# Hybrid transformer layer with linear attention, window pooling and routed experts

A Trainium2 kernel in Tile, and a series of changes to it. Each change is traced through the code, then its result is given.

The kernel projects 1024 modulated tokens through split-precision matmuls, mixes them by a gated linear recurrence and by window means of four sizes, projects back, and applies two-of-32 expert routing. `box_sums` accumulates window matrices and negative count diagonals in one PSUM bank per half, and `box_means` scales the result by reciprocal counts into `pcol`. The expert stage walks `units`, each a block of one or two experts, with the block `merged` added to one of them: Pool gathers rows of `h2_d`, the tensor engine transposes and multiplies them, and weights stream through a ring of 4 KiB-per-partition tiles called `slabs`. Rows beyond the fixed capacities go through `merged` and through a dynamic `tc.For_i` loop that reads `tab_d`. Semaphores and slot waits come from the framework's dependency tracking, with some engines held to the written order by `tc.manual_schedule`.

## The inputs

The reference program's inputs, by name, type and shape:

~~~text
x: float32 [1, 1024, 1024]
c: float32 [1, 1024]
ctx: float32 [1, 256, 1024]
c_ctx: float32 [1024]
w_ada: float32 [1, 1024, 6144]
b_ada: float32 [1, 6144]
norm1_g: float32 [1, 1024]
w_in: float32 [1, 1024, 2080]
w_decay: float32 [1, 2, 16, 256]
b_decay: float32 [1, 2, 256]
gla_norm_g: float32 [1, 128]
w_pool: float32 [1, 4, 128, 128]
pool_scale: float32 [1, 512]
w_out: float32 [1, 1024, 1024]
norm2_g: float32 [1, 1024]
w_router_group: float32 [1, 1024, 4]
w_router_expert: float32 [1, 1024, 32]
w_expert_in: float32 [1, 32, 1024, 512]
w_expert_out: float32 [1, 32, 256, 1024]
final_norm_g: float32 [1024]
~~~

## The kernel

This version passes the check below. Parts that the changes do not touch are left out, as marked.

~~~python
from contextlib import ExitStack
import concourse.bass as bass
import concourse.tile as tile
from concourse import mybir
from concourse.bass import ds
from concourse._compat import with_exitstack
F32 = mybir.dt.float32
F32R = mybir.dt.float32r
BF = mybir.dt.bfloat16
I32 = mybir.dt.int32
U32 = mybir.dt.uint32
AF = mybir.ActivationFunctionType
OP = mybir.AluOpType
AX = mybir.AxisListType
PSUM = bass.MemoryType.PSUM
DRAM = bass.MemoryType.DRAM
P = 128
D = 1024
NT = 8
NCT = 2
H = 4
E = 32
EPS = 1e-6
NX = 28
NS = 6
ND = E - NS
NP, NA, NQ, NG = NS // 2, 4, 5, 5
C_X = NS
C_A = C_X + NA
C_B = C_A + NA
C_C = C_B + NQ
C_S = C_C + NQ
C_D = C_S + NG
C_Y = C_D + 2
U_A, U_C, U_S, U_D = NP, NP + NA, NP + NA + NQ, NP + NA + NQ + NG
U_Y = U_D + 2
CAPS = [64] * NS + [32] * 5 + [48] * 5 + [64] * 5 + [80] + [96] * 3 + [112] * 2 + [128] * 3 + [P + 32, P + 64]
PLACES = [*range(NS), *range(NS, NS + 4), *range(NS + 15, NS + 19), *range(NS + 5, NS + 10),
          *range(NS + 14, NS + 9, -1), *range(NS + 19, E), NS + 4]
ORDER = [0, 1, 2, 13, 3, 14, 7, 15, 4, 8, 17, 18, 5, 9, 12, 10, 16, 6, 11]
NDB = 2
N_W1 = 2
N_W2 = 3
NXB = 3
BIG = 1.0e6
PSUM_X2 = (0, 3, 5, 7)
O_ID, O_MF, O_MB, O_CF, O_CB, O_DM, O_LE = (128 * j for j in range(7))
O_IND = 896
O_S2 = 898
O_TRI = 900
O_IO = 1028
O_I8 = 1156
O_TOK = 1164
O_RK = 1165
O_CP = O_RK + E
O_X = O_CP + E
O_TH = O_X + NX
O_TL = O_TH + NT
O_BX = O_TL + 1
WINDOWS = (2, 4, 8, 16)
BOX_AT = ((0, 768), (1, 640), (1, 0), (0, 0))
BOX_REACH = ((0, 1), (1, 1), (2, 2), (4, 4))
BOX_C = ((0, 1, 1, 1, 1, 1, 1, 1), (0, 1, 1, 1, 1, 1, 1, 2), (0, 1, 2, 2, 2, 2, 3, 4), (0, 1, 2, 3, 4, 5, 6, 7))
BOX_C0 = (0, 2, 5, 10)
N_CST = O_BX + 5 * 1024
def constants():
    import numpy as np
    s = np.arange(P)[:, None]
    t = np.arange(P)[None, :]
    c = np.zeros((P, N_CST), np.float32)
    half = P // 2
    c[:, O_ID:O_ID + P] = s == t
    c[:, O_MF:O_MF + P] = ((s <= t).astype(np.float32) - (s < half)) / 16.0
    c[:, O_MB:O_MB + P] = ((s >= t).astype(np.float32) - (s >= half)) / 16.0
    c[:, O_CF:O_CF + P] = (s > t) / 16.0
    c[:, O_CB:O_CB + P] = (s < t) / 16.0
    c[:, O_DM:O_DM + P] = 1.0 + (s == t)
    c[:, O_LE:O_LE + P] = s <= t
    c[:, O_IO:O_IO + P] = t
    c[:, O_TRI:O_TRI + P] = s < t
    c[:half, O_IND] = 1.0 / 16.0
    c[half:, O_IND + 1] = 1.0 / 16.0
    for j in range(4):
        c[32 * j, O_S2] = 1.0
        c[32 * j + 1, O_S2 + 1] = 1.0
    c[:, O_I8:O_I8 + 8] = np.arange(8)[None, :] - 1000.0
    c[:, O_TOK] = np.arange(P) + 1.0
    c[:, O_RK:O_RK + E] = PLACES
    c[:, O_CP:O_CP + E] = [CAPS[r] for r in PLACES]
    c[:, O_X:O_X + NX] = np.arange(NX)[None, :]
    c[:, O_TH:O_TH + NT] = 4 * np.arange(NT)[None, :] + s // 32
    c[:, O_TL] = np.arange(P) % 32
    inv = np.zeros((4, 16, 64), np.float32)
    row, col = np.arange(P) // 64, np.arange(P) % 64
    for g, w in enumerate(WINDOWS):
        lo = w // 2
        down, up = BOX_REACH[g]
        near = np.arange(-down, up + 1)
        if g == 3:
            near = near[[0, 2, 3, 4, 5, 8]]
        for n, d in enumerate(near):
            dr = row[:, None] - row[None, :] - 2 * d
            dc = col[:, None] - col[None, :]
            o = O_BX + BOX_AT[g][0] * 1024 + BOX_AT[g][1] + n * P
            c[:, o:o + P] = (-lo <= dr) & (dr < w - lo) & (-lo <= dc) & (dc < w - lo)
        hi = w - 1 - lo
        cnt = []
        for n in (16, 64):
            i = np.arange(n)
            cnt.append(np.clip(i + hi + 1, 0, n) - np.clip(i - lo, 0, n))
        inv[g] = 1.0 / (cnt[0][:, None] * cnt[1][None, :]).astype(np.float32)
        for i, n in enumerate(BOX_C[g]):
            o = O_BX + 2048 + (BOX_C0[g] + n) * P
            c[:, o:o + P] = -np.diag((cnt[0][2 * i:2 * i + 2, None] * cnt[1][None, :]).reshape(P))
    return c, inv.reshape(4, 1024)
def row_bcast(ap_row, n, parts=P):
    return bass.AP(tensor=ap_row.tensor, offset=ap_row.offset, ap=[[0, parts], [1, n]])
@with_exitstack
def hybrid_layer(ctx, tc, x, c, ctx_in, c_ctx, w_ada, b_ada, norm1_g, w_in, w_decay, b_decay, gla_norm_g,
# ... lines 120 to 131 left out
    const = ctx.enter_context(tc.tile_pool(name="const", bufs=1))
    dram = ctx.enter_context(tc.tile_pool(name="scratch", bufs=1, space=DRAM))
    kvb_d = [dram.tile([P, 1280], F32, name=f"kvb_d{i}") for i in range(NT)]
    g_d = [dram.tile([P, 512], F32, name=f"g_d{i}") for i in range(NT)]
    mod_d = dram.tile([4096], F32, name="mod_d")
    h2_d = dram.tile([D, D], F32, name="h2_d")
    x2_d = dram.tile([D, D], F32, name="x2_d")
    tab_d = dram.tile([P, NX, 4], I32, name="tab_d")
    ident = const.tile([P, P], F32, name="ident")
    mhalf = const.tile([P, 8], F32, name="mhalf")
    early = ctx.enter_context(tc.tile_pool(name="early", bufs=1, side="right"))
    cs = early.tile([P, D], F32, name="cs")
# ... lines 144 to 149 left out
    rowp = phr.enter_context(tc.tile_pool(name="rowp", bufs=1, side="right"))
    xp = phx.enter_context(tc.tile_pool(name="xp", bufs=4, side="right"))
    cc = xp.tile([16, P], F32, name="cc", bufs=1)
    vec = xp.tile([28, P], F32, name="vec", bufs=1)
    cT = rowp.tile([P, 8, 32], F32, name="cT")
    Acol = rowp.tile([P, 2, 8], F32, name="Acol")
    Scol = rowp.tile([P, 2, 8], F32, name="Scol")
    vcol = early.tile([P, 28], F32, name="vcol")
    n1col, pscol, shcol, sccol = vcol[:, 0:8], vcol[:, 8:12], vcol[:, 12:20], vcol[:, 20:28]
    ones_r = early.tile([P, 32], F32, name="ones_r")
    ccol = early.tile([P, 8], F32, name="ccol")
    gp.memset(ones_r, 1.0)
    sel2 = rowp.tile([P, 2], F32, name="sel2")
    gnb = rowp.tile([P, P], F32, name="gnb")
# ... lines 164 to 170 left out
    def rms_rstd(dst, ss, n, width):
        ve.tensor_scalar(dst, ss, 1.0 / width, EPS, op0=OP.mult, op1=OP.add)
        gp.tensor_tensor(dst, dst, mhalf[:, :n], OP.pow)
    def split(hi, lo, src, en=ve):
        sc.activation(hi, src, AF.Copy)
        en.tensor_tensor(lo, src, hi.bitcast(F32), OP.subtract)
    ps = ctx.enter_context(tc.tile_pool(name="ps", bufs=1, space=PSUM))
    turn = {}
    def bank(*banks):
        turn[banks] = (turn.get(banks, -1) + 1) % len(banks)
        b = banks[turn[banks]]
        return ps.tile([P, 512], F32, name=f"bank{b}", tag=f"bank{b}")
    def row_vec(pool, name, src):
        t = pool.tile([8, P], F32, name=name)
        sy.dma_start(t, src.rearrange("(k n) -> k n", n=P))
        return t
    def spread(dst, vec, k0):
        for j in range(4):
            te.matmul(dst[:, j * P:(j + 1) * P], lhsT=ident[0:8, k0 + j:k0 + j + 1].to_broadcast([8, P]), rhs=vec,
                      start=True, stop=True)
    mixp = ExitStack()
    mp = mixp.enter_context(tc.tile_pool(name="mixp", bufs=1))
    pparts = [mp.tile([P, 2, 2, NT, P], F32R, name=f"mix{j}", tag=f"mix{j}") for j in range(2)]
    mixs, pcol = {}, []
    def mix_half(j):
        mixs[j] = mp.tile([P, 4, 8, P], F32, name=f"mix{j}", tag=f"mix{j}")
        return mixs[j]
    def mix(i):
        return mixs[i // 4][:, i % 4]
    ph1 = ExitStack()
    main = ph1.enter_context(tc.tile_pool(name="main", bufs=1))
    wst = main
    hall = main.tile([P, 8, 1280], F32, name="hall")
    def load_split(pool, cols, tag, kper=2, w=w_in, bufs=4, en=ve):
        n = sum(b - a for a, b in cols)
        his, los = [None] * 8, [None] * 8
        def step(kk):
            raw = wst.tile([P, 1024], F32, name="wraw", tag="wraw", bufs=2)[:, 0:kper * n]
# ... lines 209 to 214 left out
            hi = pool.tile([P, kper, n], F32R, name=tag + "h", tag=tag + "h", bufs=bufs)
            lo = pool.tile([P, kper, n], F32R, name=tag + "l", tag=tag + "l", bufs=bufs)
# ... lines 217 to 221 left out
    def tile_split(i, en=ve):
        hh = wst.tile([P, 8, P], F32R, name="hh", bufs=2)
        hl = wst.tile([P, 8, P], F32R, name="hl", bufs=2)
        split(hh, hl, hall[:, :, i * P:(i + 1) * P], en)
        return hh, hl
    def tokproj(dst, hs, w, ks=range(8), ends=(0, 7)):
        (ah, al), (bh, bl) = ([[t[:, k] for k in range(8)] if not isinstance(t, list) else t for t in h] for h in (hs, w))
        for k in ks:
            te.matmul(dst, lhsT=ah[k], rhs=bh[k], start=(k == ends[0]), stop=False)
            te.matmul(dst, lhsT=ah[k], rhs=bl[k], start=False, stop=False)
            te.matmul(dst, lhsT=al[k], rhs=bh[k], start=False, stop=(k == ends[1]))
    arow = [None]
    def ada_bias(bg, g):
        arow[0] = bg
        ve.memset(bg, 0.0)
        sy.dma_start(bg[0:P:32, :], b_ada[D * g:D * (g + 1)].rearrange("(j n) -> j n", n=256))
    def ada_sum(acc, g, k):
        if k == 0:
            ada_bias(rowp.tile([P, 256], F32, name="bg"), g)
        wt = rowp.tile([P, D], F32, name="wat", bufs=3)
# ... lines 242 to 254 left out
    with tc.tile_pool(name="pp", bufs=2) as pp, \
# ... lines 256 to 258 left out
        def x_load(i):
            xs = xts[i] = xp.tile([P, D], F32, name="xs")
            sy.dma_start(xs, x[i * P:(i + 1) * P] if i < NT else ctx_in[(i - NT) * P:(i - NT + 1) * P])
        rs, sums_ = {}, {}
        def x_sq(i):
            junk = xp.tile([P, D], BF, name="junk", bufs=1)
            ss = xp.tile([P, 1], F32, name="ss")
            sc.activation(junk, xts[i], AF.Square, accum_out=ss)
            rs[i] = xp.tile([P, 1], F32, name="rstd")
            sums_[i] = ss
        def x_rs(i):
            rms_rstd(rs[i], sums_[i], 1, float(D))
        def x_scale(i):
            ve.tensor_scalar(xts[i], xts[i], rs[i], None, op0=OP.mult)
# ... lines 273 to 285 left out
        def cols_load(kp):
            raw = wraw[kp] = wst.tile([P, 2, 512], F32, name="wraw", tag="wraw", bufs=2)
            sy.dma_start(raw, w_in[kp * 256:(kp + 1) * 256, 1568:2080].rearrange("(k p) n -> p k n", p=P))
            wa[kp] = []
            for kk in range(2):
                for s in range(2):
                    n = 4 * kp + 2 * kk + s
                    t = (rowp.tile([P, D], F32, name="wat", bufs=3) if n % 7 < 3 else
                         xp.tile([P, D], F32, name="wa", bufs=4)).rearrange("p (k n) -> p k n", n=256)
# ... lines 295 to 298 left out
        def ada_cols(kp):
# ... lines 300 to 305 left out
            r = ada[kp] = xp.tile([P, 512], F32, name="adar", bufs=2)
# ... lines 307 to 317 left out
        def wp_split(kp, en=gp):
            hi = pp.tile([P, 2, 512], F32R, name="wph", bufs=4)
            lo = pp.tile([P, 2, 512], F32R, name="wpl", bufs=4)
            split(hi, lo, wraw[kp], en)
            for j in range(2):
                wph[2 * kp + j] = hi[:, j]
                wpl[2 * kp + j] = lo[:, j]
        def affine(en, k, lo, hi, t):
            part = hall[:, k, lo:hi]
            if en is sc:
                sc.activation(part, part, AF.Identity, scale=Acol[:, t, k:k + 1], bias=Scol[:, t, k:k + 1])
            else:
                en.tensor_scalar(part, part, Acol[:, t, k:k + 1], Scol[:, t, k:k + 1], op0=OP.mult, op1=OP.add)
        ph_ = {}
        def prep(half, k, en=None):
            if en is not None:
                affine(en, k, half * 512, half * 512 + 512, 0)
            hh = pp.tile([P, 512], F32R, name="phh", bufs=4)
            hl = pp.tile([P, 512], F32R, name="phl", bufs=4)
            split(hh, hl, hall[:, k, half * 512:(half + 1) * 512])
            ph_[half, k] = hh, hl
        def pool_mm(acc, half, k, js):
            hh, hl = ph_[half, k]
            for j in js:
                ts = slice(j * P, (j + 1) * P)
                te.matmul(acc[j], lhsT=hh[:, ts], rhs=wph[k], start=(k == 0), stop=False)
                te.matmul(acc[j], lhsT=hh[:, ts], rhs=wpl[k], start=False, stop=False)
            for j in js:
                te.matmul(acc[j], lhsT=hl[:, j * P:(j + 1) * P], rhs=wph[k], start=False, stop=(k == 7))
        def pool_out(acc, half, js):
            for j in js:
                i = 4 * half + j
                for m in range(2):
                    src = acc[j][:, m * 256:(m + 1) * 256].rearrange("p (g c) -> p g c", g=2)
                    split(pparts[m][:, :, 0, i], pparts[m][:, :, 1, i], src)
# ... lines 353 to 422 left out
        racc = pp.tile([P, D], F32, name="racc", bufs=1)
        def row_step():
            ada_sum(racc, 2, next(rows_))
# ... lines 426 to 471 left out
        gpool = phg.enter_context(tc.tile_pool(name="gp", bufs=2, side="right"))
# ... lines 473 to 488 left out
    def box_sums(g, box):
        down, up = BOX_REACH[g]
        tab, at = BOX_AT[g]
        accs = []
        for half in range(2):
            acc = bank(2, 3, 6, 7)
            accs.append(acc)
            todo = []
            for s in range(4 * half, 4 * half + 4):
                n = BOX_C0[g] + BOX_C[g][s]
                todo.append((s, box[2 + n // 8][:, n % 8 * P:(n % 8 + 1) * P], s, s))
            for s in range(NT):
                lo, hi = max(s - down, 4 * half), min(s + up, 4 * half + 3)
                if lo > hi:
                    continue
                near = lo - s + down
                if g == 3 and near:
                    near = 1 if hi - s < up else 6 - (hi - lo + 1)
                o = at + near * P
                todo.append((s, box[tab][:, o:o + (hi - lo + 1) * P], lo, hi))
            for n, (s, rhs, lo, hi) in enumerate(todo):
                dst = acc[:, (lo - 4 * half) * P:(hi + 1 - 4 * half) * P]
                for j in range(2):
                    te.matmul(dst, lhsT=pparts[g // 2][:, g % 2, j, s], rhs=rhs, start=(n + j == 0),
                              stop=(n == len(todo) - 1 and j == 1))
        return accs
    def box_means(g, accs):
        inv = kvw.tile([P, D], F32, name="inv")
        gp.dma_start(inv, row_bcast(inv_d[g], D))
        for half in range(2):
            ts = slice(half * 512, (half + 1) * 512)
            ve.tensor_tensor(pcol[g][:, ts], accs[half], inv[:, ts], OP.mult)
    phw = ExitStack()
    kvw = phw.enter_context(tc.tile_pool(name="kvw", bufs=1))
    box = []
    for j in range(5):
        t = wst.tile([P, D], F32, name="wraw", tag="wraw", bufs=2)
        sy.dma_start(t, cst_d[:, O_BX + j * D:O_BX + (j + 1) * D])
        box.append(kvw.tile([P, D], F32R, name=f"wv{'lh'[j // 4]}", tag=f"wv{'lh'[j // 4]}", bufs=4))
        sc.activation(box[j], t, AF.Copy)
    wdec = kvw.tile([P, H, 2, 64], F32R, name="wdec")
    wdec_in = gpool.tile([P, 512], F32, name="gs").rearrange("p (h d k) -> p h d k", h=H, d=2)
# ... lines 531 to 536 left out
    sc.activation(wdec, wdec_in, AF.Copy)
    for lo, hi in ((64, 96), (96, P)):
        ve.tensor_tensor(wdec[lo:hi], wdec_in[lo:hi], wdec[lo:hi].bitcast(F32), OP.subtract)
    sc.activation(wdec[64:65], wdec_in[64:65], AF.Copy)
    ada_acc = kvw.tile([P, D], F32, name="wvh", tag="wvh", bufs=4)
# ... lines 542 to 544 left out
    for i in range(NT):
# ... lines 546 to 548 left out
        gs = (gpool.tile([P, 512], F32, name="gs") if i < NT - 1 else
              wst.tile([P, D], F32, name="wraw", tag="wraw", bufs=2)[:, 0:512])
# ... lines 551 to 573 left out
    sd = ctx.enter_context(tc.tile_pool(name="sd", bufs=1, side="right"))
    St = sd.tile([P, 2, H, P], F32, name="St")
    dS = sd.tile([P, NT + NCT, H, P], F32, name="dS")
    phs = ExitStack()
    smain = phs.enter_context(tc.tile_pool(name="smain", bufs=1, side="right"))
    aexts = [smain.tile([P, P], F32R, name=f"aext{j}") for j in range(2)]
# ... lines 580 to 582 left out
    sums = smain.tile([P, O_DM - O_MF], F32R, name="sums")
    mask_f, mask_b, ctx_f, ctx_b = (sums[:, o - O_MF:o - O_MF + P] for o in (O_MF, O_MB, O_CF, O_CB))
    wpg = smain.tile([P, 4, P], F32, name="wpg")
    rows = smain.tile([24, P], F32, name="rows")
    sy.dma_start(wpg, w_pool[0].rearrange("g c d -> c g d"))
    X = smain.tile([P, NT + NCT, 3, H], F32, name="X")
    def hview(ap):
        return ap.rearrange("p (h r d) -> p h r d", h=H, r=2)
    def dir_bcast(ap):
        return ap.rearrange("p (h d) -> p h d", h=H)[:, :, None, :].to_broadcast([P, H, 2, 64])
# ... lines 593 to 602 left out
    with tc.tile_pool(name="kv", bufs=2) as kv:
        raw = kv.tile([P, O_DM - O_MF], F32, name="t1")
# ... lines 605 to 609 left out
        def k_proj(n, ks):
            if ks[0] == 0:
                st[n] = dict(hs=tile_split(order[n]), pk=bank(2, 3))
            tokproj(st[n]["pk"][:, 0:288], st[n]["hs"], wka, ks)
        def v_proj(n, ks):
            if ks[0] == 0:
                st[n]["pv"] = bank(6, 4)
            tokproj(st[n]["pv"], st[n]["hs"], wv, ks)
        def decay_in(n):
            s = st[n]
            kvb = s["kvb"] = kv.tile([P, 1280], F32, name="kvb")
# ... lines 621 to 625 left out
        def decay_T(n):
            s = st[n]
            aext = aexts[n % 2]
            pa = bank(1)
            te.transpose(pa[:, 0:P], aext.bitcast(F32), ident)
            aT = s["aT"] = kv.tile([P, P], F32R, name="aT")
            ve.tensor_copy(aT, pa[:, 0:P])
        def decay(n):
# ... lines 634 to 636 left out
            t1 = s["t1"] = kv.tile([P, 512], F32, name="t1")
            la = s["la"] = kv.tile([P, 512], F32, name="la", bufs=1)
# ... lines 639 to 642 left out
            s["ls"] = [kv.tile([P, 512], F32R, name=name, bufs=1) for name in ("lah", "lal")]
# ... lines 644 to 680 left out
        def q_proj(i):
            hs = tile_split(i, ve)
            pq = bank(2, 3)
            tokproj(pq[:, 0:256], hs, wq)
            sc.activation(hall[:, i, D:], pq[:, 0:256], AF.Copy, scale=0.125)
        def v_out(n):
            s = st[n]
            sc.activation(s["kvb"][:, 768:1280], s["pv"], AF.Copy)
            if order[n] < NT:
                sy.dma_start(kvb_d[order[n]], s["kvb"])
        def step(n, prev):
            state(n)
            return state_step(0, n, order[n], prev, n == 9) if n else prev
        gacc = dS[:, 6:8].rearrange("p i h e -> p (i h e)")
        def ada_step(g, k):
            wt = wst.tile([P, D], F32, name="wraw", tag="wraw", bufs=2)
# ... lines 697 to 701 left out
            if k == 7:
                ada_bias(wst.tile([P, D], F32, name="wraw", tag="wraw", bufs=2)[:, 0:256], g)
# ... lines 704 to 744 left out
    wop = ph1.enter_context(tc.tile_pool(name="wop", bufs=1))
# ... lines 746 to 750 left out
    rc = rp.enter_context(tc.tile_pool(name="rc", bufs=1))
    wr = rc.tile([P, 8, 36], F32, name="wr")
    sy.dma_start(wr[:, :, 0:4], w_rg[0].rearrange("(k p) n -> p k n", p=P))
    sy.dma_start(wr[:, :, 4:36], w_re[0].rearrange("(k p) n -> p k n", p=P))
    tri = rc.tile([P, P], BF, name="tri")
    ones = rc.tile([P, P], BF, name="ones")
    gp.dma_start(tri, cst_d[:, O_TRI:O_TRI + P])
    gp.memset(ones, 1.0)
    csl = rc.tile([P, O_BX - O_IO], F32, name="csl")
# ... lines 760 to 762 left out
    bias = rc.tile([P, 36], F32, name="bias")
    lga = rc.tile([P, NT, 36], F32, name="lga")
    ss0 = rc.tile([P, NT], F32, name="ss0")
    def logit_part(src, *banks):
        pt = bank(*banks)
        for j in range(4):
            te.transpose(pt[:, j * P:(j + 1) * P], src[:, j * P:(j + 1) * P], ident)
        return pt
    def logit_mm(b, xT):
        pl = bank(3)[:, 0:36]
        for j in range(4):
            te.matmul(pl, lhsT=xT[:, j], rhs=wr[:, 4 * b + j], start=(j == 0), stop=(j == 3))
        return pl
    def out_proj(i, w):
        hh = wst.tile([P, 8, P], F32R, name="hh", bufs=2)
        hl = wst.tile([P, 8, P], F32R, name="hl", bufs=2)
        src = mix(i)
        sc.activation(hh, src, AF.Copy)
        (gp if i and w is not wo else ve).tensor_tensor(hl, src, hh.bitcast(F32), OP.subtract)
        return bank(2) if w is wo else bank(0, 2), (hh, hl)
    with tc.tile_pool(name="qp", bufs=2) as qp:
        wbs = qp.tile([P, 36], F32, name="wbs", bufs=1)
        onef = qp.tile([P, P], F32, name="onef", bufs=1)
        gp.memset(onef, 1.0)
        def pool_mix(half):
            po = [bank(*((0, 1, 7, 2), (0, 1, 7, 3))[half]) for g in range(4)]
            for g in range(4):
                te.matmul(po[g], lhsT=wpg[:, g], rhs=pcol[g][:, half * 512:(half + 1) * 512], start=True, stop=True)
            for g in range(4):
                sc.activation(mixs[half][:, :, 4 + g], po[g].rearrange("p (i n) -> p i n", i=4), AF.Copy,
                              scale=pscol[:, g:g + 1])
        def router_cols():
            pt = bank(6, 4, 5)
            te.transpose(pt[:, 0:24], rows, ident[:24, :24])
            col = qp.tile([P, 24], F32, name="col", bufs=1)
            ve.tensor_copy(col, pt[:, 0:24])
            ve.scalar_tensor_tensor(col[:, 8:16], col[:, 8:16], 1.0, col[:, 16:24], op0=OP.add, op1=OP.mult)
            wb = qp.tile([P, 8, 36], F32, name="wb", bufs=1)
# ... lines 801 to 803 left out
        def router_bias():
            pb = bank(6, 4, 5)
            te.matmul(pb[:, 0:36], lhsT=onef, rhs=wbs, start=True, stop=True)
            ve.tensor_copy(bias, pb[:, 0:36])
        at = {}
        tb = [(6, 4)]
        def qk_rows(i):
# ... lines 811 to 813 left out
            vb = qp.tile([P, 256], F32, name="vb", bufs=3)
            sy.dma_start(vb, kvb_d[i][:, D:])
            s["v"] = [kvb[:, 768:896], kvb[:, 896:1024], vb[:, 0:P], vb[:, P:]]
            s["g"] = qp.tile([P, 512], F32, name="gs2")
            sy.dma_start(s["g"], g_d[i])
            kb = s["kb"] = qp.tile([P, 512], F32, name="kb")
# ... lines 820 to 824 left out
        def qk_T(i):
            s = at[i]
            s["q"] = qp.tile([P, 512], F32, name="qbT", bufs=3)
            s["k"] = qp.tile([P, 512], F32, name="kbT")
# ... lines 829 to 836 left out
        def scores(i):
# ... lines 838 to 843 left out
            am = s["a"] = qp.tile([P, H, P], F32, name="am", bufs=1)
# ... lines 845 to 847 left out
        def mix_heads(i):
# ... lines 849 to 854 left out
            og = s["o"] = qp.tile([P, H, P], F32, name="og", bufs=1)
            sc.activation(og.rearrange("p h t -> p (h t)"), po, AF.Square)
            ss = qp.tile([P, H], F32, name="oss")
# ... lines 858 to 861 left out
        def mix_out(i):
            pt = bank(*tb[0])
            for h in range(H):
                te.transpose(pt[:, h * P:(h + 1) * P], at[i]["o"][:, h], ident)
            sc.activation(mix(i)[:, 0:4], pt.rearrange("p (h t) -> p h t", h=H), AF.Copy)
        early0 = {}
        def out0_pool(i):
            if i < 2:
                hs = [wst.tile([P, 8, P], F32R, name=name, bufs=2) for name in ("hh", "hl")]
                ph = [h[:, 4:8] for h in hs]
            else:
                hs = None
                pl = wst.tile([P, 8, P], F32R, name="wraw", tag="wraw", bufs=2)
# ... lines 875 to 879 left out
        def out0(i):
            ts_ = slice(i * P, (i + 1) * P)
            xr = qp.tile([P, 512], F32, name="xr")
            sy.dma_start(xr, x[ts_, 0:512])
            if i in early0:
                po, hs = early0[i]
                if hs is None:
                    hs = [wst.tile([P, 8, P], F32R, name=name, bufs=2) for name in ("hh", "hl")]
# ... lines 888 to 892 left out
            x2 = at[i]["x2"] = qp.tile([P, 512], F32, name="x2h")
# ... lines 894 to 897 left out
        def logit0(i):
            pt = logit_part(at[i]["x2"], *tb[0])
            xT = qp.tile([P, 4, P], F32, name="xT")
            sc.activation(xT, pt.rearrange("p (j t) -> p j t", j=4), AF.Copy)
            at[i]["xT"] = xT
        def logit0_mm(i):
            sc.activation(lga[:, i], logit_mm(0, at[i]["xT"]), AF.Copy)
        with tc.manual_schedule(engines={mybir.EngineType.PE}):
# ... lines 906 to 912 left out
            for n in range(NT + 6):
# ... lines 914 to 922 left out
                if n == 6:
                    sc.dma_start(shm, row_bcast(mod_d[D:2 * D], D))
                    sc.dma_start(scm, row_bcast(mod_d[2 * D:3 * D], D))
                    for b in range(2):
                        ns = slice(b * 512, (b + 1) * 512)
                        n2b = qp.tile([P, 512], F32, name="xr")
# ... lines 929 to 937 left out
    late = ctx.enter_context(tc.tile_pool(name="late", bufs=1, side="right"))
    idx = late.tile([P, E], I32, name="idx")
    wtab = late.tile([P, U_Y + 1], F32, name="wtab")
    idx_x = late.tile([P, NX], I32, name="idx_x")
    wtab_x = late.tile([P, NX], F32, name="wtab_x")
    eid_x = late.tile([P, NX], I32, name="eid_x")
    nxm = late.tile([P, 1], I32, name="nxm")
    one = late
    w1p = ctx.enter_context(tc.tile_pool(name="w1p", bufs=1, side="right"))
    ohall = one.tile([P, NT, 2, E], BF, name="ohall")
    ohb = one.tile([P, NT, E], BF, name="ohb")
    wgt = one.tile([P, NT, 2], F32, name="wgt")
    posall = one.tile([P, NT, 2], F32, name="posall")
    tok = one.tile([P, NT], F32, name="tok")
    rst = one.tile([P, NT], F32, name="rst")
# ... lines 953 to 955 left out
    op = ph2.enter_context(tc.tile_pool(name="op", bufs=2))
    rt = ph2.enter_context(tc.tile_pool(name="rt", bufs=1))
    x2b = [op.tile([P, D], F32, name=f"x2b{j}", bufs=1) for j in range(3)]
    tsum, wsum = (bank(b)[:, 0:3 * E] for b in (7, 5))
    iota_b = one.tile([P, P], BF, name="iota_b")
    gp.tensor_copy(iota_b, iota)
    tot = one.tile([P, E], BF, name="tot")
    def first(t, val, top, n):
        for i in range(val.shape[1]):
            ve.scalar_tensor_tensor(t[:, i], val[:, i], top[:, i], i8[:, 0:n], op0=OP.is_ge, op1=OP.mult)
    def route(a, b):
        m = b - a
        rs = slice(a, b)
        def tl(name, *shape):
            return rt.tile([P, m, *shape], F32, name=name, tag=f"{name}{b // NT}")
# ... lines 971 to 974 left out
        G = tl("G", 4)
# ... lines 976 to 993 left out
        O = tl("O", 2, 8)
# ... lines 995 to 1028 left out
    def stage(r, other=iter(())):
        for done in r:
            next(other, None)
            if done:
                return
    def total(a):
        t = rt.tile([P, E], F32, name="tot_f")
        ve.tensor_reduce(t, ohb[:, 0:a].rearrange("p i e -> p e i"), AX.X, OP.add)
        sc.activation(tot, t, AF.Copy)
# ... lines 1038 to 1048 left out
    def place(a, b, pc, S):
        m = b - a
        rs = slice(a, b)
        jk = rt.tile([P, m, 2, E], F32, name="jk", tag="jk")
# ... lines 1053 to 1060 left out
    def places_of(a, b):
        return rt.tile([P, b - a, 2, P], BF, name="S", tag=f"S{b // NT}")
    def values(a, b):
        V = rt.tile([P, b - a, 2, 6, E], BF, name="V", tag=f"V{b // NT}")
        for i in range(a, b):
            sc.activation(V[:, i - a, :, 0], ohall[:, i], AF.Copy, scale=tokh[:, i:i + 1])
        sc.activation(V[:, :, :, 1], ohall[:, a:b], AF.Copy, scale=tokl)
        sc.activation(V[:, :, :, 2], ohall[:, a:b], AF.Copy)
        return V
    def weights(a, b, V, en=gp):
        rest = rt.tile([P, b - a, 2], F32, name="rest", tag="rest")
        part = rt.tile([P, b - a, 2, 3], BF, name="part", tag="part")
# ... lines 1073 to 1080 left out
    def finish_idx(ix, tokens):
        ve.tensor_scalar(ix, tokens, BIG, None, op0=OP.add)
    def tables(dst, V, S, k0, k1, start=True, stop=True, e0=0):
        m = S.shape[1]
        for i in range(m):
            for ch in range(2):
                te.matmul(dst.rearrange("p (a e) -> p a e", e=E - e0), lhsT=S[:, i, ch], rhs=V[:, i, ch, k0:k1, e0:],
                          start=(start and i + ch == 0), stop=(stop and i == m - 1 and ch == 1))
    wo2, wo2_steps = load_split(wop, [(512, 1024)], "wo", w=w_out)
    def slab(pool, tag, bufs=1):
        return pool.tile([P, D], F32, name=tag, tag=tag, bufs=bufs)
    sds = [dS[:, 2 * j:2 * j + 2].rearrange("p i h e -> p (i h e)") for j in range(5)]
    slabs = [sds[4], St.rearrange("p a h e -> p (a h e)"), sds[0], hslab[3], sds[1], *hslab[4:6], sds[2], *hslab[6:8],
             sds[3], *hslab[8:10], cs]
    slabs += [slab(w1p, f"wx{j}") for j in range(N_W1)] + [slab(wst, "wraw", 2) for j in range(2)]
    slabs += [mix(j).rearrange("p k n -> p (k n)") for j in range(NT)]
    slabs += [slab(wst, "hl", 2) for j in range(2)]
    ring = [0]
    def next_slab():
        ring[0] += 1
        return slabs[(ring[0] - 1) % len(slabs)]
    def wslab(src):
        t = next_slab()
        for h in range(2):
            half = src[h * P:(h + 1) * P] if src.shape[0] > P else src[:, h * 512:(h + 1) * 512]
            sy.dma_start(t[:, h * 512:(h + 1) * 512], half)
        return t
    def expert_slab(e, j):
        src = w_e_in if j < 4 else w_e_out
        src = src[e] if isinstance(e, int) else src[ds(e, 1), :, :].rearrange("a k n -> (a k) n")
        n = 256 if j < 4 else P
        return wslab(src[(j % 4) * n:(j % 4 + 1) * n])
    po1, x1, h1 = {}, {}, {}
    def out1_in(i):
        ts_ = slice(i * P, (i + 1) * P)
        xr = x1[i] = op.tile([P, 512], F32, name="xr", bufs=3)
        sy.dma_start(xr, x[ts_, 512:1024])
        sy.dma_start(x2b[i % 3][:, 0:512], x2_d[ts_, 0:512])
        po1[i], h1[i] = out_proj(i, wo2)
    def out1_x2(i):
        x2 = x1[i]
        junk = x2b[i % 3][:, 512:]
        ve.tensor_tensor(junk, po1[i], gta[:, 512:], OP.mult)
        ve.tensor_tensor(x2, junk, x2, OP.add)
        sy.dma_start(x2_d[i * P:(i + 1) * P, 512:], x2)
        sc.activation(junk, x2, AF.Square, accum_out=rst[:, i:i + 1])
    def out1_rstd(i):
        ss = rst[:, i:i + 1]
        ve.tensor_tensor(ss, ss, ss0[:, i:i + 1], OP.add)
        rms_rstd(ss, ss, 1, float(D))
    def out1_bias(i):
        ve.scalar_tensor_tensor(lga[:, i], lga[:, i], rst[:, i:i + 1], bias, op0=OP.mult, op1=OP.add)
# ... lines 1133 to 1143 left out
    def logit1(i):
        pt = logit_part(x1[i], 6, 4)
        xT = x1[i, "T"] = op.tile([P, 4, P], F32, name="xT", bufs=1)
        sc.activation(xT, pt.rearrange("p (j t) -> p j t", j=4), AF.Copy)
    def logit1_mm(i):
        pl = logit_mm(1, x1[i, "T"])
        ve.scalar_tensor_tensor(lga[:, i], pl, rst[:, i:i + 1], lga[:, i], op0=OP.mult, op1=OP.add)
    with tc.manual_schedule(engines={mybir.EngineType.PE, mybir.EngineType.DVE}):
# ... lines 1152 to 1155 left out
        for n in range(NT):
# ... lines 1157 to 1181 left out
            if n == 5:
                SA = places_of(0, 3)
# ... lines 1184 to 1186 left out
                VA = values(0, 3)
# ... lines 1188 to 1197 left out
        SB = places_of(3, 6)
        VB = values(3, 6)
# ... lines 1200 to 1204 left out
        tab = rt.tile([P, 3, E], F32, name="tab_ab")
# ... lines 1206 to 1214 left out
        VC = values(6, 8)
        t1, t2 = (rt.tile([P, NS], F32, name=f"tab_{j}") for j in range(2))
        ve.scalar_tensor_tensor(t1, tab[:, 0, ND:], 32.0, tab[:, 1, ND:], op0=OP.mult, op1=OP.add)
        ve.scalar_tensor_tensor(t2, tab[:, 2, ND:], -BIG, t1, op0=OP.mult, op1=OP.add)
        SC = places_of(6, 8)
# ... lines 1220 to 1227 left out
        tfin = one.tile([P, 2, E], F32, name="tfin")
# ... lines 1229 to 1232 left out
        cnt = one.tile([P, E], F32, name="cnt")
# ... lines 1234 to 1239 left out
        tab = rt.tile([P, 3, E], F32, name="tab_ab")
# ... lines 1241 to 1245 left out
    mo = ph3.enter_context(tc.tile_pool(name="mo", bufs=2))
    slabs += [slab(wop, tag, 4) for tag in ("woh", "wol") for j in range(4)]
    gtm = mo.tile([P, D], F32, name="gtm", bufs=1)
# ... lines 1249 to 1253 left out
    rank = one.tile([E, 1], F32, name="rank")
    M = one.tile([E, E], F32, name="M")
    here = one.tile([P, 1], F32, name="here")
    eid = one.tile([1, E], I32, name="eid")
    def expert_order():
        key = one.tile([E, E], F32, name="key")
        t = one.tile([E, E], F32, name="key_t")
        col = one.tile([E, 1], F32, name="key_c")
# ... lines 1262 to 1268 left out
    def order_tables():
# ... lines 1270 to 1275 left out
        tT = mo.tile([E, 2, P], F32, name="tT", bufs=1)
# ... lines 1277 to 1292 left out
    def excess(dst, src):
        ve.tensor_scalar(dst, src, 0.0, None, op0=OP.is_gt)
        for j in range(1, 8):
            if j % 4 == 0:
                yield
            ve.scalar_tensor_tensor(dst, src, float(P * j), dst, op0=OP.is_gt, op1=OP.add)
    def extra_blocks():
        ones_e = one.tile([E, P], F32, name="ones_e")
        gp.memset(ones_e, 1.0)
        zer = one.tile([P, E], F32, name="zer")
        gp.memset(zer, 0.0)
        dg = one.tile([E, 3, E], F32, name="dg")
        cap = one.tile([E, 1], F32, name="cap")
# ... lines 1306 to 1313 left out
        er = one.tile([P, 3, E], F32, name="er")
        ve.tensor_copy(er[:, 0:2], pt[:, 0:2 * E].rearrange("p (a e) -> p a e", a=2))
        over = one.tile([P, E], F32, name="over")
        nx = one.tile([P, E], F32, name="nx")
# ... lines 1318 to 1332 left out
        obt = mo.tile([P, NT * 2, E], BF, name="obt", tag="tT", bufs=1)
        oh = ohall.rearrange("p i c e -> p (i c) e")
        pr = one.tile([P, 3, NT * 2], F32, name="pr")
# ... lines 1336 to 1343 left out
        q, tm, fl, slot, sec = (one.tile([P, NT * 2], F32, name=f"xq{j}") for j in range(5))
# ... lines 1345 to 1365 left out
        for i in range(0, NT, 2):
            ox = mo.tile([P, 4, NX], F32, name="ox", bufs=1)
            ve.tensor_tensor(ox, xnum[:, None, :].to_broadcast([P, 4, NX]),
                             xb[:, 2 * i:2 * i + 4, None].to_broadcast([P, 4, NX]), OP.is_equal)
            V = mo.tile([P, 4, 2, NX], F32, name="Vx", bufs=1)
# ... lines 1371 to 1376 left out
            for j in range(4):
                n = 2 * i + j
                S = mo.tile([P, P], F32, name="Sx")
# ... lines 1380 to 1384 left out
        tfx = mo.tile([P, 2 * NX], F32, name="tfx", bufs=1)
# ... lines 1386 to 1388 left out
        pt = bank(7)
        te.matmul(pt[64:96, 0:1], lhsT=ident[:, 0:32], rhs=tfx[:, NX:NX + 1], start=True, stop=True)
        ve.tensor_copy(wtab[64:96, U_Y:], pt[64:96, 0:1])
        ve.tensor_copy(wtab[0:64, U_Y:], tfx[0:64, NX + 1:NX + 2])
        tab = one.tile([P, NX, 4], I32, name="tab")
        ve.tensor_copy(tab[:, :, 0], idx_x)
        ve.tensor_copy(tab[:, :, 1], eid_x)
        ve.tensor_copy(tab[:, :, 2].bitcast(F32), wtab_x)
        ve.tensor_scalar(tab[:, :, 3], xnum, BIG, -NDB * BIG, op0=OP.mult, op1=OP.add)
        sy.dma_start(tab_d, tab)
    nblk = [0]
    class Block:
        def __init__(self, parts, wt):
            self.parts = [(ev, pre, bass.IndirectOffsetOnAxis(ap=ix[0:hi - lo].bitcast(U32), axis=0), slice(lo, hi))
                          for ev, pre, ix, lo, hi in parts]
            self.m = m = parts[-1][4]
            ends = [p[3] for p in parts[1:]] + [m]
            self.cols = [[slice(c, min(c + n, end)) for c in range(p[3], end, n)]
                         for p, end in zip(parts, ends) for n in [64 if len(parts) > 1 else P]]
            self.wt = wt[0:m]
        def gather(self):
            self.xg = xbufs[nblk[0] % NXB][0:self.m]
            nblk[0] += 1
            for ev, pre, ix, q in self.parts:
                gp.indirect_dma_start(out=self.xg[q], out_offset=None, in_=h2_d, in_offset=ix, bounds_check=D - 1,
                                      oob_is_err=False)
        def weights(self, j):
            for (ev, pre, ix, q), cols in zip(self.parts, self.cols):
                if j not in pre:
                    if callable(ev):
# ... lines 1419 to 1421 left out
                    pre[j] = expert_slab(ev, j)
                for c in cols:
                    yield pre[j], c
        def rows(self):
            m = self.m
            self.xT = wst.tile([P, 8, P], F32, name="hh", bufs=2)[:, :, 0:m]
            for b in range(2):
                pt = bank(6, 4)[:, 0:4 * m]
                for j in range(4):
                    k = 4 * b + j
                    te.transpose(pt[:, j * m:(j + 1) * m], self.xg[:, k * P:(k + 1) * P], ident[0:m, 0:m])
# ... lines 1433 to 1446 left out
        def gate(self):
            m = self.m
            ga = self.ga = mo.tile([P, 256], F32, name="ga")[0:m]
            sc.activation(ga, self.ph[0:m, 0:256], AF.Silu)
            ve.tensor_tensor(ga, ga, self.ph[0:m, 256:512], OP.mult)
        def gate_T(self):
            m = self.m
            pt = bank(6, 4)[:, 0:2 * m]
            for j in range(2):
                te.transpose(pt[:, j * m:(j + 1) * m], self.ga[:, j * P:(j + 1) * P], ident[0:m, 0:m])
            self.gT = mo.tile([P, 2, P], F32, name="gT")[:, :, 0:m]
            sc.activation(self.gT, pt.rearrange("p (j t) -> p j t", j=2), AF.Copy)
        def products2(self):
# ... lines 1460 to 1467 left out
            y = mo.tile([P, D], F32, name="y")[0:m]
# ... lines 1469 to 1472 left out
        def w2(self):
            self.scatter(self.products2())
        def scatter(self, y, shift=None):
            for ev, pre, ix, q in self.parts:
                if shift is not None:
                    moved = mo.tile([P, 1], I32, name="moved")
# ... lines 1479 to 1482 left out
        def gather_x2(self):
            (ev, pre, ix, q), = self.parts
            self.x2 = next_slab()[0:self.m]
            gp.indirect_dma_start(out=self.x2, out_offset=None, in_=x2_d, in_offset=ix, bounds_check=D - 1,
                                  oob_is_err=False)
        def w2_sum(self):
            y = self.y = self.products2()
            (ev, pre, ix, q), = self.parts
            ve.tensor_tensor(y, y, self.x2, OP.add)
        def w2_out(self):
            (ev, pre, ix, q), = self.parts
            y = self.y
            ss = stats(y, self.x2)
# ... lines 1496 to 1499 left out
    def stats(src, junk):
        ss = mo.tile([P, 1], F32, name="ss3", bufs=3)[0:src.shape[0]]
        sc.activation(junk, src, AF.Square, accum_out=ss)
        ve.tensor_scalar(ss, ss, 1.0 / D, EPS, op0=OP.mult, op1=OP.add)
        gp.tensor_tensor(ss, ss, mhalf[0:src.shape[0], 0:1], OP.pow)
        return ss
    def part(c, lo):
        ev = ND + c if c < NS else lambda: sy.value_load(eid[0:1, c:c + 1], min_val=0, max_val=E - 1)
        return ev, {}, idx[:, c:c + 1], lo, lo + min(CAPS[PLACES[c]], P)
    extra = extra_blocks()
    top = [part(C_D + j, 0) for j in range(2)]
    merged = Block([(*top[1][0:2], idx_x[:, 1:2], 0, 64), (*top[0][0:2], idx_x[:, 0:1], 64, 96), part(C_Y, 96)],
                   wtab[:, U_Y:])
    def unit(u):
        if u < U_A:
            parts = [part(u, 0), part(u + NP, 64)]
        elif u < U_C:
            parts = [part(C_A + u - U_A, 0), part(C_X + u - U_A, 96)]
        elif u < U_S:
            parts = [part(C_C + u - U_C, 0), part(C_B + u - U_C, 64)]
        elif u < U_D:
            parts = [part(C_S + u - U_S, 0)]
        else:
            parts = [top[u - U_D]]
        return [Block(parts, wtab[:, u:u + 1])] + [merged] * (u == U_D + 1)
    units = [unit(u) for u in ORDER]
    blocks = [b for u in units for b in u]
    row_order, gather_order = iter(blocks), iter(blocks)
    def gather():
        b = next(gather_order, None)
        if b:
            if b is merged:
                for _ in extra:
                    pass
            b.gather()
    def rows():
        next(row_order).rows()
        gather()
    with tc.manual_schedule(engines={mybir.EngineType.PE}):
# ... lines 1539 to 1542 left out
        for n in range(-1, len(units) - 2):
# ... lines 1544 to 1564 left out
            for b in v:
                b.w1(3)
                if todo:
                    rows()
                    todo -= 1
            for b in v:
                b.gate()
# ... lines 1572 to 1578 left out
    with tc.manual_schedule(engines={mybir.EngineType.PE, mybir.EngineType.Pool, mybir.EngineType.DVE,
# ... lines 1580 to 1595 left out
        for i in range(NT):
            sy.dma_start(y1[i], x2_d[i * P:(i + 1) * P])
        m = last.m
        sel = wst.tile([P, NT, P], F32R, name="hl", bufs=2)
        yp = [wst.tile([P, D], F32R, name="wraw", tag="wraw", bufs=2)[0:m] for k in range(2)]
# ... lines 1601 to 1607 left out
        for n in range(2):
            ns = slice(n * 512, (n + 1) * 512)
            split(yp[0][:, ns], yp[1][:, ns], y[:, ns])
        pts, ss = {}, {}
        def add(i):
            pts[i] = [bank(5, 3, 7, 6, 4, 0, 2, 1) for n in range(2)]
            on_pe = i in PSUM_X2
            for n in range(2 * on_pe):
                te.matmul(pts[i][n], lhsT=ident, rhs=y1[i][:, n * 512:(n + 1) * 512], start=True, stop=False)
            for n in range(2):
                ns = slice(n * 512, (n + 1) * 512)
                for k in range(2):
                    te.matmul(pts[i][n], lhsT=sel[0:m, i], rhs=yp[k][:, ns], start=(k == 0 and not on_pe), stop=(k == 1))
                if not on_pe:
                    ve.tensor_tensor(y1[i][:, ns], pts[i][n], y1[i][:, ns], OP.add)
        def sums(i):
            if i in PSUM_X2:
                return [(pts[i][n], slice(n * 512, (n + 1) * 512)) for n in range(2)]
            return [(y1[i], slice(0, D))]
        def tile_stats(i):
            s = mo.tile([P, 2], F32, name="ss3", bufs=3)
# ... lines 1629 to 1636 left out
        def finish(i):
            for t, ns in sums(i):
                ve.scalar_tensor_tensor(y1[i][:, ns], t, ss[i], fgb[:, ns], op0=OP.mult, op1=OP.mult)
            sy.dma_start(out[i * P:(i + 1) * P], y1[i])
# ... lines 1641 to 1648 left out
    with tc.For_i(NDB, nxv) as n:
        row = mo.tile([P, 4], I32, name="row")
        sy.dma_start(row, tab_d[:, ds(n, 1), :].rearrange("p a f -> p (a f)"))
        ev = sy.value_load(row[0:1, 1:2], min_val=0, max_val=E - 1)
        b = Block([(ev, {}, row[:, 0:1], 0, P)], row[:, 2:3].bitcast(F32))
        last.scatter(y, row[:, 3:4])
        b.gather()
        b.rows()
# ... lines 1657 to 1667 left out
_INS = ["x", "c", "ctx", "c_ctx", "w_ada", "b_ada", "norm1_g", "w_in", "w_decay", "b_decay", "gla_norm_g", "w_pool",
        "pool_scale", "w_out", "norm2_g", "w_router_group", "w_router_expert", "w_expert_in", "w_expert_out",
        "final_norm_g"]
_OUTS = [((1, 1024, 1024), "float32")]
def kernel(**inputs):
    import numpy as _np
    import concourse.bacc as _bacc
    import concourse.tile as _tile
    from concourse import mybir as _mybir
    from concourse.bass_utils import run_bass_kernel_spmd as _run
    nc = _bacc.Bacc("TRN2", target_bir_lowering=False, num_devices=1)
    arrays, args = {}, []
    named = [(name, _np.ascontiguousarray(inputs[name])) for name in _INS]
    named += list(zip(("const_a", "const_b"), constants()))
    for name, a in named:
        arrays[f"in_{name}_dram"] = a
        args.append(nc.dram_tensor(f"in_{name}_dram", a.shape, _mybir.dt.from_np(a.dtype), kind="ExternalInput").ap())
    for i, (shape, dtype) in enumerate(_OUTS):
        dt = _mybir.dt.from_np(_np.dtype(dtype))
        args.append(nc.dram_tensor(f"out_{i}_dram", shape, dt, kind="ExternalOutput").ap())
# ... lines 1688 to 1692 left out
~~~

## The check

Each version is built for the chip and then run in the instruction-level simulator with its race detector on. The run must end, and the outputs must be finite and agree with the reference within bounds. A version can fail by a data race (a PSUM bank conflict among them), a semaphore race, a deadlock, NaN or inf, wrong values, a read of memory that it has not written, or a refusal by the build. The simulator fills memory that was never written with NaN and refuses most reads of bytes that still belong to an earlier tile. Tile gives a tile its slot at its first write; tiles of one tag take their slots in the order in which the code first writes them, while other ready work may be reordered; a deadlock over slots is found when the kernel is built.

## Change 1, to the kernel above

~~~diff
--- before.py
+++ after.py
@@ -506,6 +506,9 @@
                     near = 1 if hi - s < up else 6 - (hi - lo + 1)
                 o = at + near * P
                 todo.append((s, box[tab][:, o:o + (hi - lo + 1) * P], lo, hi))
+                if lo <= s <= hi:
+                    n = BOX_C0[g] + BOX_C[g][s]
+                    todo.append((s, box[2 + n // 8][:, n % 8 * P:(n % 8 + 1) * P], s, s))
             for n, (s, rhs, lo, hi) in enumerate(todo):
                 dst = acc[:, (lo - 4 * half) * P:(hi + 1 - 4 * half) * P]
                 for j in range(2):
~~~

The change makes `box_sums` append the count-diagonal product for `s` to `todo` inside the loop over all tiles, beside the appends of the earlier loop. Two things are to be checked: whether the list's only `start=True` matmul precedes every other write to its `acc` bank, and whether each `s` of a half contributes its `BOX_C` diagonal to `acc` exactly once.

The loop `for s in range(4 * half, 4 * half + 4):` still stands ahead of the loop over all tiles, and its first entry is the diagonal of `s = 4 * half`. The matmul with `n + j == 0` is therefore the first of the list. The Trainium skill's PSUM page says that such a matmul clears the written bits of the whole bank on the quadrants it writes, so every later column is first overwritten and then added to. The first place holds.

That first loop already appends one diagonal for each of the half's four tiles. In the second loop `lo` is `max(s - down, 4 * half)` and `hi` is `min(s + up, 4 * half + 3)`, so `if lo <= s <= hi:` is true for exactly those four tiles. With `g` 0 and `half` 0, `todo` holds four window entries and eight diagonals.

Each diagonal is minus the window count. `acc` becomes the window sum minus twice count times x, and `box_means` writes mean minus 2x to `pcol` where mean minus x belongs. `pool_mix` carries that error on.

Verdict: it gives wrong values.

Result: the version gave wrong values.

~~~text
output 0 (1, 1024, 1024): relative error 4.117e-01 (under 2e-2 is asked for); farthest at (0, 186, 82): 8.668741226196289 for 4.223141670227051
~~~

## Change 2, to the kernel above

~~~diff
--- before.py
+++ after.py
@@ -1101,9 +1101,7 @@
         return slabs[(ring[0] - 1) % len(slabs)]
     def wslab(src):
         t = next_slab()
-        for h in range(2):
-            half = src[h * P:(h + 1) * P] if src.shape[0] > P else src[:, h * 512:(h + 1) * 512]
-            sy.dma_start(t[:, h * 512:(h + 1) * 512], half)
+        sy.dma_start(t, src.rearrange("(p h) n -> p (h n)", h=src.shape[0] // P))
         return t
     def expert_slab(e, j):
         src = w_e_in if j < 4 else w_e_out
@@ -1395,7 +1393,7 @@
         ve.tensor_copy(tab[:, :, 1], eid_x)
         ve.tensor_copy(tab[:, :, 2].bitcast(F32), wtab_x)
         ve.tensor_scalar(tab[:, :, 3], xnum, BIG, -NDB * BIG, op0=OP.mult, op1=OP.add)
-        sy.dma_start(tab_d, tab)
+        extra_tab.append(tab)
     nblk = [0]
     class Block:
         def __init__(self, parts, wt):
@@ -1403,8 +1401,8 @@
                           for ev, pre, ix, lo, hi in parts]
             self.m = m = parts[-1][4]
             ends = [p[3] for p in parts[1:]] + [m]
-            self.cols = [[slice(c, min(c + n, end)) for c in range(p[3], end, n)]
-                         for p, end in zip(parts, ends) for n in [64 if len(parts) > 1 else P]]
+            n = P if len(parts) == 1 else 64 if all(p[3] % 64 == 0 for p in parts) else 32
+            self.cols = [[slice(c, min(c + n, end)) for c in range(p[3], end, n)] for p, end in zip(parts, ends)]
             self.wt = wt[0:m]
         def gather(self):
             self.xg = xbufs[nblk[0] % NXB][0:self.m]
@@ -1429,7 +1427,8 @@
                 pt = bank(6, 4)[:, 0:4 * m]
                 for j in range(4):
                     k = 4 * b + j
-                    te.transpose(pt[:, j * m:(j + 1) * m], self.xg[:, k * P:(k + 1) * P], ident[0:m, 0:m])
+                    te.transpose(pt[:, j * m:(j + 1) * m], self.xg[:, k // 2 * 256 + k % 2:(k // 2 + 1) * 256:2],
+                                 ident[0:m, 0:m])
                 pt = pt.rearrange("p (j t) -> p j t", j=4)
                 if b:
                     ve.tensor_copy(self.xT[:, 4:8], pt)
@@ -1506,6 +1505,7 @@
     def part(c, lo):
         ev = ND + c if c < NS else lambda: sy.value_load(eid[0:1, c:c + 1], min_val=0, max_val=E - 1)
         return ev, {}, idx[:, c:c + 1], lo, lo + min(CAPS[PLACES[c]], P)
+    extra_tab = []
     extra = extra_blocks()
     top = [part(C_D + j, 0) for j in range(2)]
     merged = Block([(*top[1][0:2], idx_x[:, 1:2], 0, 64), (*top[0][0:2], idx_x[:, 0:1], 64, 96), part(C_Y, 96)],
@@ -1593,6 +1593,7 @@
             sc.activation(fgb[:, h * 512:(h + 1) * 512], pt, AF.Copy)
         y1 = [next_slab() for i in range(NT)]
         jk = next_slab()
+        sy.dma_start(tab_d, extra_tab[0])
         for i in range(NT):
             sy.dma_start(y1[i], x2_d[i * P:(i + 1) * P])
         m = last.m
~~~

The change loads each expert slab by one row-paired DMA, strides the transposes of `self.xg` by two, narrows some `cols` slices and moves the `tab_d` store to the closing section. Two things are to be checked: whether slab and `self.xT` carry the same contraction row on every partition for each `k`, and whether `extra_tab[0]` exists and reaches `tab_d` before the `For_i` loop reads it.

With `h` equal to 2, "(p h) n -> p (h n)" puts row 256j + 2p + h of `w_e_in` on partition p of slab j, from column 512h. For k = 2j + h that is row 256(k // 2) + 2p + k % 2. The slice `self.xg[:, k // 2 * 256 + k % 2:(k // 2 + 1) * 256:2]` has 128 columns, and its transpose puts that same feature on partition p of `self.xT[:, k]`. Each k keeps its slab half. Slabs of `w_e_out` have 128 rows, so `h` is 1 and nothing moves. The 32-wide `cols` start at 0, 32, 64 and 96, each stay inside one 32-partition quadrant, and cover the same rows.

`extra_tab = []` precedes `extra = extra_blocks()`. `gather()` drains `extra` when it reaches `merged`, index 12 of the 20 blocks, since 18 stands at index 11 of `ORDER` and its unit holds `merged` second. The unit loop, running to n = 16, is past it when `extra_tab[0]` is evaluated. `tab` lives in `late`, open to the end. `tab_d` is a tracked tile, so the later load of `row` waits for the store's completion semaphore, which the skill's DMA page requires between dependent DMAs.

Verdict: it passes the check.

Result: the version passed the check.

## Change 3, to the kernel above

~~~diff
--- before.py
+++ after.py
@@ -91,27 +91,14 @@
     c[:, O_TH:O_TH + NT] = 4 * np.arange(NT)[None, :] + s // 32
     c[:, O_TL] = np.arange(P) % 32
     inv = np.zeros((4, 16, 64), np.float32)
-    row, col = np.arange(P) // 64, np.arange(P) % 64
-    for g, w in enumerate(WINDOWS):
+    for g, w in enumerate((2, 4, 8, 16)):
         lo = w // 2
-        down, up = BOX_REACH[g]
-        near = np.arange(-down, up + 1)
-        if g == 3:
-            near = near[[0, 2, 3, 4, 5, 8]]
-        for n, d in enumerate(near):
-            dr = row[:, None] - row[None, :] - 2 * d
-            dc = col[:, None] - col[None, :]
-            o = O_BX + BOX_AT[g][0] * 1024 + BOX_AT[g][1] + n * P
-            c[:, o:o + P] = (-lo <= dr) & (dr < w - lo) & (-lo <= dc) & (dc < w - lo)
         hi = w - 1 - lo
         cnt = []
         for n in (16, 64):
             i = np.arange(n)
             cnt.append(np.clip(i + hi + 1, 0, n) - np.clip(i - lo, 0, n))
         inv[g] = 1.0 / (cnt[0][:, None] * cnt[1][None, :]).astype(np.float32)
-        for i, n in enumerate(BOX_C[g]):
-            o = O_BX + 2048 + (BOX_C0[g] + n) * P
-            c[:, o:o + P] = -np.diag((cnt[0][2 * i:2 * i + 2, None] * cnt[1][None, :]).reshape(P))
     return c, inv.reshape(4, 1024)
 def row_bcast(ap_row, n, parts=P):
     return bass.AP(tensor=ap_row.tensor, offset=ap_row.offset, ap=[[0, parts], [1, n]])
~~~

The change removes from `constants()` the code that fills the window matrices and negative count diagonals from `O_BX` on, and writes the window sizes as a literal. Two things are to be checked: whether `inv` keeps the values that `box_means` multiplies by, and whether the `cst_d` columns that are copied into `box` still hold the matrices that `box_sums` uses as `rhs`.

The kept lines compute `lo = w // 2`, `hi = w - 1 - lo`, both arrays of `cnt` and `inv[g]`. The literal `(2, 4, 8, 16)` equals `WINDOWS`, and the deleted `row` and `col` served only the deleted fills. `inv` therefore holds the same reciprocal counts, and `box_means` multiplies by the right numbers.

`c` starts as `np.zeros((P, N_CST), np.float32)`, with `O_BX` at 1266 and `N_CST` at 6386. The last remaining fill is `c[:, O_TL]`, column 1265, so columns 1266 to 6385 stay zero. The loop over `j in range(5)` copies exactly those five blocks of 1024 columns into `box`.

Every `rhs` in `box_sums` is a slice of `box`: window matrices from `box[0]` and `box[1]`, diagonals from `box[2]` to `box[4]`. The first matmul writes zeros and the others write or add zeros, so both `accs` are zero. Zero times `inv` leaves `pcol` zero, and `pool_mix` fills `mixs[half][:, :, 4 + g]` with zeros. The run ends with finite numbers, but the whole window-pooling branch is missing from the output.

Verdict: it gives wrong values.

Result: the version gave wrong values.

~~~text
output 0 (1, 1024, 1024): relative error 4.792e-01 (under 2e-2 is asked for); farthest at (0, 676, 277): 0.773170530796051 for 6.507106781005859
~~~
